# A change to a kernel

A Trainium2 kernel in raw Bass. Each change is traced through the code before it is run; then its result is given, and at the end why.

## The inputs

From the reference program:

~~~python
D_MODEL = 1024
BATCH = 1
SEQ = 512
DEPTH = 1
HGRN_HEADS = 8
HGRN_DK = 128
HGRN_DV = 128
HGRN_WIDTH = HGRN_HEADS * HGRN_DK
HGRN_CHUNK = 64
CONV_CH = D_MODEL // 2
CONV_WIDTH = 31
N_EXPERTS = 16
N_GROUPS = 4
EXPERTS_PER_GROUP = N_EXPERTS // N_GROUPS
TOP_K = 2
EXPERT_FF = 512
IN_COLS = 4 * HGRN_WIDTH + 2 * CONV_CH + 2 * D_MODEL
EPS = 1e-6
kernel_name = "hgrn2_conformer_gated_moe_adaln"
_drawn_inputs = setup_inputs
def setup_inputs(seed: int = 0) -> dict:
    key = jax.random.key(seed)
    ks = jax.random.split(key, 24)
    f32 = jnp.float32
    def nrm(k, shape, scale):
        return jax.random.normal(k, shape, f32) * scale
    H_DV = HGRN_HEADS * HGRN_DV
    return {
        "x": nrm(ks[0], (BATCH, SEQ, D_MODEL), 1.0),
        "c": nrm(ks[1], (BATCH, D_MODEL), 1.0),
        "w_ada": nrm(ks[2], (DEPTH, D_MODEL, 6 * D_MODEL), 0.5 * D_MODEL ** -0.5),
        "b_ada": nrm(ks[3], (DEPTH, 6 * D_MODEL), 0.02),
        "norm_mix_g": 1.0 + nrm(ks[4], (DEPTH, D_MODEL), 0.02),
        "w_in": nrm(ks[5], (DEPTH, D_MODEL, IN_COLS), D_MODEL ** -0.5),
        "hgrn_lb_logits": nrm(ks[6], (DEPTH, HGRN_WIDTH), 0.5),
        "hgrn_onorm_g": 1.0 + nrm(ks[7], (DEPTH, HGRN_HEADS, HGRN_DV), 0.02),
        "w_o_hgrn": nrm(ks[8], (DEPTH, H_DV, D_MODEL), H_DV ** -0.5),
        "conv_w": nrm(ks[9], (DEPTH, CONV_WIDTH, CONV_CH), CONV_WIDTH ** -0.5),
        "conv_b": nrm(ks[10], (DEPTH, CONV_CH), 0.02),
        "conv_ln_g": 1.0 + nrm(ks[11], (DEPTH, CONV_CH), 0.02),
        "conv_ln_b": nrm(ks[12], (DEPTH, CONV_CH), 0.02),
        "w_o_conv": nrm(ks[13], (DEPTH, CONV_CH, D_MODEL), CONV_CH ** -0.5),
        "w_out": nrm(ks[14], (DEPTH, D_MODEL, D_MODEL), D_MODEL ** -0.5),
        "norm_ffn_g": 1.0 + nrm(ks[15], (DEPTH, D_MODEL), 0.02),
        "w_router": nrm(ks[16], (D_MODEL, N_EXPERTS), D_MODEL ** -0.5),
        "router_bias": nrm(ks[17], (N_EXPERTS,), 0.01),
        "w_gate_e": nrm(ks[18], (DEPTH, N_EXPERTS, D_MODEL, EXPERT_FF), D_MODEL ** -0.5),
        "w_up_e": nrm(ks[19], (DEPTH, N_EXPERTS, D_MODEL, EXPERT_FF), D_MODEL ** -0.5),
        "w_down_e": nrm(ks[20], (DEPTH, N_EXPERTS, EXPERT_FF, D_MODEL), EXPERT_FF ** -0.5),
        "final_norm_g": 1.0 + nrm(ks[21], (D_MODEL,), 0.02),
    }
def setup_inputs(seed=0):
    import zlib
    import numpy as np
    out = dict(_drawn_inputs(seed))
    spreads = {}
    factors = {'norm_mix_g': 4.899,
     'hgrn_onorm_g': 22.958,
     'conv_b': 34.136,
     'conv_ln_g': 51.424,
     'conv_ln_b': 64.0,
     'final_norm_g': 7.608,
     'norm_ffn_g': 8.0,
     'router_bias': 8.0}
    for name, (base, spread) in spreads.items():
        noise = np.random.default_rng([zlib.crc32(name.encode()), seed]).standard_normal(out[name].shape)
        drawn = base * np.exp(spread * noise) if base else spread * noise
        out[name] = __import__('jax').numpy.asarray(drawn.astype(out[name].dtype))
    for name, factor in factors.items():
        out[name] = (out[name] * factor).astype(out[name].dtype)
    return out
~~~

## The kernel

This version passes the check below. Parts that the changes do not touch are left out, as marked.

~~~python
from contextlib import ExitStack
import concourse.bass as bass
from concourse import mybir
import numpy as np
F32 = mybir.dt.float32
F32R = mybir.dt.float32r
I32 = mybir.dt.int32
ACT = mybir.ActivationFunctionType
ALU = mybir.AluOpType
AX = mybir.AxisListType
P = 128
T = 512
D = 1024
KT = D // P
TT = T // P
# ... lines 16 to 19 left out
CT = CC // P
CW = 31
PADW = CW - 1
NE = 16
FF = 512
EPS = 1e-6
CHW = 256
NUNIT = QH * TT
NLEV = 7
NJ = 24
NPAIR = 2 * T
PADIDX = 1 << 14
C_C, C_BADA, C_GMIX, C_LB, C_ON = 0, 8, 24, 32, 40
C_CW, C_CB, C_LG, C_LB2, C_WR = 48, 48 + CT * CW, 52 + CT * CW, 56 + CT * CW, 60 + CT * CW
C_ALL = C_WR + KT * NE
# ... lines 35 to 42 stand in the diff
        chunks += [(k, 2 * qd + i) for k in ("fz", "q", "iv", "og") for i in range(2)]
    chunks += [("gb", i) for i in range(4)] + [("yb", i) for i in range(2)]
    for i in range(4):
        chunks += [("ga", i), ("ya", i)]
    chunks += [("wo", i) for i in range(4)]
    steps = []
    for n, (kind, i) in enumerate(chunks):
# ... lines 50 to 52 left out
def trunk_kernel(nc, xT, x, cols, consts, masks, w_ada, b_ada_row, w_in, w_o_hgrn, w_o_conv,
# ... lines 54 to 57 left out
    for s, (kind, tile, _, _) in enumerate(steps):
        at_step[(kind, tile)] = s
    tmp_no = {}
    for s, (kind, tile, _, _) in enumerate(steps):
        if kind in ("iv", "og", "ga"):
            tmp_no[s] = len(tmp_no)
    sigs = [s for s, (kind, _, _, _) in enumerate(steps) if kind in ("iv", "og")]
    tmp_no2 = {s: n for n, s in enumerate(sigs)}
    ctx = ExitStack()
    with ctx:
# ... lines 68 to 82 left out
        h_hi = at("h_hi", "HT", [P, KT, T], F32R)
        h_lo = at("h_lo", "HT", [P, KT, T], F32R, 16384)
# ... lines 85 to 107 left out
        xt_t = at("xt_t", "ON0", [P, KT, T])
        xsq = at("xsq", "CS", [P, KT, T])
        ada_c = at("ada_c", "UACC", [P, 8, CHW], F32, 4 * CT * (T + PADW))
        ada_w = [at(f"ada_w{i}", r, [P, KT, CHW]) for i, r in
                 enumerate(("F", "K", "Q", "V", "TOT", "OG", "DG", "ST"))]
# ... lines 113 to 115 left out
        m_hi = at("m_hi", "CS", [P, KT, T], F32R)
        m_lo = at("m_lo", "TOT", [P, KT, T], F32R)
        ada_acc = at("ada_acc", "UACC", [P, 4, D])
        ada_p = [at("ada_p0", "DG", [P, KT, CHW]), at("ada_p1", "ST", [P, KT, CHW])]
        rows = at("rows", "ON0", [P, 4, D])
        x2_t = at("x2_t", "Q", [P, TT, D])
        h2_t = at("h2_t", "F", [P, TT, D])
        h2T = at("h2T", "TOT", [P, KT, T])
        gffn = at("gffn", "TMP", [P, D])
        cols_t = at("cols_t", "COLS", [P, C_ALL])
# ... lines 126 to 129 left out
        sc_T = at("sc_T", "RST", [NE, T])
        mod1 = at("mod1", "SMALL", [P, 16])
        cact = at("cact", "SMALL", [P, 8], F32, 64)
        lbc = at("lbc", "SMALL", [P, 32], F32, 96)
        eps_c = at("eps_c", "SMALL", [P, 1], F32, 224)
        nst = at("nst", "SMALL", [P, 8], F32, 256)
        wsel = at("wsel", "SMALL", [P, 2, TT], F32, 288)
        jobs_i = at("jobs_i", "SMALL", [P, NJ + 8], I32, 320)
# ... lines 138 to 145 left out
        e_raw = [at(f"e_raw{c}", r, [P, 2048], F32, o) for c, (r, o) in
                 enumerate((("WRAW", 0), ("WRAW", 8192), ("DG", 0), ("ON0", 0), ("OG", 0), ("ST", 0)))]
        slot_at = (("HT", 0), ("HT", 16384), ("WS", 0), ("WS", 16384), ("UACC", 0), ("CS", 0))
        e_hi = [at(f"e_hi{c}", r, [P, 2048], F32R, o) for c, (r, o) in enumerate(slot_at)]
        e_lo = [at(f"e_lo{c}", r, [P, 2048], F32R, o + 8192) for c, (r, o) in enumerate(slot_at)]
# ... lines 151 to 158 left out
        gfin = at("gfin", "TMP", [P, D])
        fin = [at("fin0", "HT", [P, 2, D]), at("fin1", "HT", [P, 2, D], F32, 8192),
# ... lines 161 to 168 left out
        ha = ctx.enter_context(nc.psum_tensor("ha", [P, 4, 512], F32))
        ident = con_t[:, K_ID:K_ID + P]
        ones = con_t[:, K_ONE:K_ONE + P]
# ... lines 172 to 187 left out
        s_p0 = sem("pre_pe")
# ... lines 189 to 193 left out
        s_rdone = sem("x_normed")
        s_ac = sem("ada_first_accumulated")
        s_md = sem("ada_columns_done")
        s_lb = sem("lower_bounds_done")
        s_h32 = sem("h_float32")
        s_hh = sem("h_hi_done")
# ... lines 200 to 259 left out
        s_er = [sem(f"expert_raw{c}_loaded") for c in range(6)]
        s_hg = sem("gate_up_hi_done")
        s_lg2 = sem("gate_up_lo_done")
        s_hd = sem("down_hi_done")
        s_ld2 = sem("down_lo_done")
# ... lines 265 to 281 left out
        s_fl = [sem(f"final_loaded{i}") for i in range(TT)]
        s_gl = sem("final_gain_loaded")
        s_f1 = sem("final_first_added")
        s_f2 = sem("final_second_added")
        s_fr = sem("final_root_inverted")
        s_fo = sem("final_done")
        s_fa = sem("final_act")
        s_out = sem("out_written")
        block = ctx.enter_context(nc.Block())
        def evacuated(eng, s):
            eng.wait_ge(s_free[s % 2], s // 2 + 1)
        def tile_ready(eng, s):
            eng.wait_ge(s_tile, s + 1)
        last_step = {n: s for s, (_, _, n, _) in enumerate(steps)}
        def chunk_used(eng, n):
            eng.wait_ge(s_tile, last_step[n] + 1)
# ... lines 298 to 304 left out
        for qd in range(2):
# ... lines 306 to 308 left out
            for n, x_ in enumerate(("x1", "x2", "x3", "x4")):
# ... lines 310 to 332 left out
            if kind == "yb":
                return w_o_conv[0].rearrange("(k p) n -> p k n", p=P)[:, :, 512 * i:512 * (i + 1)]
            w = w_o_hgrn if kind == "ya" else w_out
            return w[0].rearrange("(k p) n -> p k n", p=P)[:, :, CHW * i:CHW * (i + 1)]
        def chunk_view(ap, n):
# ... lines 338 to 347 stand in the diff
        def _(sp):
            sp.dma_start(cols_t[:, :], cols).then_inc(s_par, 16)
# ... lines 350 to 356 stand in the diff
                    sp.dma_start(mask_t[:, :], masks).then_inc(s_par2, 16)
                if n >= 2:
                    sp.wait_ge(s_lo, n - 1)
                sp.dma_start(chunk_view(w_raw, n), chunk_source(n)).then_inc(s_raw[n % 2], 16)
                if n == gn - 1:
                    sp.wait_ge(s_az, 1)
                    sp.dma_start(ada_acc[0:1, :, :].rearrange("p a n -> p (a n)"), b_ada_row).then_inc(s_ab, 16)
                if chunks[n] == ("wo", 1):
                    sp.wait_ge(s_ml, KT)
                    sp.dma_start(gffn[:, :], g_ffn.broadcast_to([P, D])).then_inc(s_gf, 16)
                if chunks[n] == ("wo", 0):
                    chunk_used(sp, n - 1)
                    sp.dma_start(x2_t[:, :, :], x.rearrange("(a p) d -> p a d", p=P)).then_inc(s_x, 16)
            sp.wait_ge(s_lo, NCH)
            sp.wait_ge(s_aa, 16 * 8)
            for c in range(3):
                expert_load(sp, 0, c)
# ... lines 374 to 376 left out
            expert_load(sp, 0, 3)
            sp.wait_ge(s_n2, 1)
            sp.dma_start(gfin[:, :], g_final.broadcast_to([P, D])).then_inc(s_gl, 16)
            sp.wait_ge(s_lg, 1)
            expert_load(sp, 0, 4)
            sp.wait_ge(s_jb, 1)
            sp.wait_ge(s_ig, 1)
            expert_load(sp, 0, 5)
            sp.wait_ge(s_g, 16)
            e1 = sp.value_load(jobs_i[0:1, 1:2], min_val=0, max_val=NE - 1)
            for c in range(4):
# ... lines 388 to 402 stand in the diff
            sp.wait_ge(s_ys, 16 * before_last + 48)
            for tt in range(TT):
                sp.dma_start(fin[tt][:, :, :], y_dram.rearrange("(c a p) d -> a p c d", c=2, p=P)[tt]).then_inc(s_fl[tt], 16)
            for tt in range(TT):
                sp.wait_ge(s_fo, tt + 1)
                sp.dma_start(out[P * tt:P * (tt + 1), :], fin[tt][:, 0, :]).then_inc(s_out, 16)
            sp.wait_ge(s_out, 16 * TT)
        @block.tensor
        def _(pe):
# ... lines 412 to 414 left out
                return pe.matmul(outap, a_lo, b_hi, start=False, stop=last)
            pe.wait_ge(s_par, 16 * 2)
            for k in range(KT):
                pe.wait_ge(s_xsq, k + 1)
# ... lines 419 to 438 stand in the diff
                        evacuated(pe, at_step[("q", 4 * qd + h)])
                    pe.wait_ge(s_dg, 4 * qd + 4)
                    if qd == 0:
                        pe.wait_ge(s_sq0, 1)
                    for u in range(NUNIT):
                        mm = pe.matmul(pp[:, u:u + 1], dg_t[:, u // TT, P * (u % TT):P * (u % TT) + P],
                                       ones[:, 0:1], start=True, stop=True)
# ... lines 446 to 455 left out
                    h, c = u // TT, u % TT
                    mm = pe.matmul(pp[:, 64 * u:64 * u + 64], k_t[:, h, P * c:P * c + P],
                                   tblk(q_t[:, h, P * c:P * c + P], m, 1), start=True, stop=True)
                mm.then_inc(s_lvl, 1)
# ... lines 460 to 466 stand in the diff
                        for h in range(QH):
                            mm = pe.transpose(ha[:, c, P * h:P * h + P], k_t[:, h, P * c:P * c + P], ident)
                    mm.then_inc(s_x1, 1)
                elif what == "x2":
# ... lines 471 to 473 left out
                    for c in range(3):
                        for h in range(QH):
                            mm = pe.matmul(ha[:, c, P * h:P * h + P], kd_t[:, QH * c + h, :],
                                           v_t[:, c, DK * h:DK * h + DK], start=True, stop=True)
                    mm.then_inc(s_x2, 1)
                elif what == "x3":
# ... lines 480 to 482 left out
                    for h in range(QH):
                        for c in range(TT):
                            o = ha[:, h, P * c:P * c + P]
# ... lines 486 to 491 left out
                else:
                    pe.wait_ge(s_oc, 2 * (qd + 1))
                    for h in range(QH):
                        mm = pe.matmul(ha[:, h, :], mean_v, osq[:, h, :], start=True, stop=True)
# ... lines 496 to 506 left out
            def rows_part(n):
# ... lines 508 to 512 left out
                for b in range(4):
                    mm = pe.matmul(ha[:, b, :], ones, ada_acc[:, 2 * n + b // 2, 512 * (b % 2):512 * (b % 2) + 512],
                                   start=True, stop=True)
                mm.then_inc(s_ar, 1)
            for s, (kind, tile, n, t) in enumerate(steps):
# ... lines 518 to 523 left out
                if kind in ("iv", "wo"):
                    a_hi, a_lo = (h_hi, h_lo) if kind == "iv" else (m_hi, m_lo)
                    for j in range(2):
                        tk = slice(P * (2 * t + j), P * (2 * t + j) + P)
                        for k in range(KT):
                            if kind == "wo" and tile == 0 and j == 0:
                                pe.wait_ge(s_ml, k + 1)
                            mm = mm3(bank[:, CHW * j:CHW * (j + 1)], a_hi[:, k, tk], a_lo[:, k, tk],
                                     hi[:, k, :], lo[:, k, :], k == 0, k == KT - 1)
                else:
                    kk = CT if kind == "yb" else KT
                    for k in range(kk):
# ... lines 536 to 547 left out
                        mm = mm3(bank, hi[:, k, P * t:P * t + P], lo[:, k, P * t:P * t + P],
                                 b_hi, b_lo, k == 0, k == kk - 1)
# ... lines 550 to 590 left out
            for t2 in range(TT - 1):
                for tt in range(t2 + 1, TT):
                    pe.matmul(pp[:, 576 + NE * tt:576 + NE * tt + NE], ones, chosen[:, NE * t2:NE * t2 + NE],
                              start=False, stop=(t2 == TT - 2))
            pe.matmul(pp[:, 640:704], ones, chosen, start=True, stop=True).then_inc(s_rk, 1)
# ... lines 596 to 600 left out
            def tokens(i, first=False):
# ... lines 602 to 606 left out
                for k in range(KT):
                    mm = pe.transpose(pp[:, P * k:P * k + P], xg[:, P * k:P * k + P], ident)
                mm.then_inc(s_xp, 1)
            def half(i, c, ps):
                pe.wait_ge(s_lg2, 4 * i + c + 1)
                hi, lo = expert_view(e_hi[c], c), expert_view(e_lo[c], c)
                for k in range(4):
                    kk = 4 * (c % 2) + k
                    mm = mm3(ps, he_hi[:, P * kk:P * kk + P], he_lo[:, P * kk:P * kk + P],
                             hi[:, k, :], lo[:, k, :], kk == 0, kk == KT - 1)
# ... lines 617 to 628 left out
            def act_t(i, first=False):
# ... lines 630 to 632 left out
                for k in range(4):
                    mm = pe.transpose(ha[:, 0, P * k:P * k + P], a_t[:, P * k:P * k + P], ident)
                mm.then_inc(s_ad, 1)
            def down(i):
                pe.wait_ge(s_ael, i + 1)
                pe.wait_ge(s_y, i + 1)
                for c in (4, 5):
                    pe.wait_ge(s_ld2, 2 * i + c - 3)
                    hi, lo = expert_view(e_hi[c], c), expert_view(e_lo[c], c)
                    for k in range(2):
                        kk = 2 * (c - 4) + k
                        for b in range(2):
                            mm = mm3(ha[:, 1 + b, :], ae_hi[:, P * kk:P * kk + P], ae_lo[:, P * kk:P * kk + P],
                                     hi[:, k, 512 * b:512 * b + 512], lo[:, k, 512 * b:512 * b + 512],
                                     kk == 0, kk == 3)
# ... lines 648 to 655 left out
            before_last = pe.value_load(jobs_i[0:1, NJ:NJ + 1], min_val=14, max_val=21)
            with pe.Fori(2, before_last + 2) as i:
# ... lines 658 to 662 left out
            down(before_last)
            act_t(before_last + 1)
            down(before_last + 1)
        def raw_ready(eng, n):
            eng.wait_ge(s_raw[n % 2], 16 * (n // 2 + 1))
        def expert_raw(eng, j, c):
            eng.wait_ge(s_er[c], 16 * (j + 1))
            return e_raw[c]
        @block.scalar
        def _(act):
            act.wait_ge(s_par, 16 * 2)
            act.activation(cact[:, :], cols_t[:, C_C:C_C + 8], ACT.Sigmoid).then_inc(s_cs, 1)
            act.wait_ge(s_xt, 16)
            for k in range(KT):
                act.activation(xsq[:, k, :], xt_t[:, k, :], ACT.Square).then_inc(s_xsq, 1)
            act.wait_ge(s_eps, 1)
            act.wait_ge(s_p0, 1)
            act.activation(rst[:, :], pp[:, 0:T], ACT.Sqrt, bias=eps_c[:, 0:1]).then_inc(s_sq0, 1)
            def load_table(func, n):
                if n:
                    act.wait_ge(s_wm, n)
                act.activation(warm[:, :], eps_c[:, 0:1], func).then_inc(s_wm, 1)
            def split_hi(n):
                raw_ready(act, n)
                if n >= 2:
# ... lines 688 to 695 stand in the diff
            def evacuate(s, kind, tile, n, t):
                bank = proj[:, s % 2, :]
                if kind == "cb":
                    tile_ready(act, s)
                    act.activation(acc[:, tile, :], bank, ACT.Sigmoid).then_inc(s_free[s % 2], 1)
# ... lines 701 to 707 left out
                elif kind in ("iv", "og"):
                    tile_ready(act, s)
                    before = [q for q in tmp_no if tmp_no[q] == tmp_no[s] - 2]
                    if before:
                        evacuated(act, before[0])
# ... lines 713 to 735 left out
                elif kind == "wo":
# ... lines 737 to 739 left out
                    for j in range(2):
# ... lines 741 to 743 left out
                        act.activation(fsq[:, CHW * (q % 4):CHW * (q % 4) + CHW] if q % 8 < 4 else
                                       fsq2[:, CHW * (q % 4):CHW * (q % 4) + CHW],
                                       x2_t[:, tt, CHW * (tile // 2):CHW * (tile // 2) + CHW], ACT.Square,
# ... lines 747 to 752 left out
            def ada_load(g):
# ... lines 754 to 758 left out
                for pc in range(2):
                    col = 2 * D + CHW * (2 * (g // 2) + pc)
                    kk = slice(4 * (g % 2), 4 * (g % 2) + 4)
                    act.dma_start(ada_p[pc][:, kk, :], wa[:, kk, col:col + CHW]).then_inc(s_ap[g % 2], 16)
            def item(what):
                if what[0] == "x1":
                    act.wait_ge(s_x1, what[1] + 1)
                    act.activation(kd_t[:, :, :].rearrange("p a b -> p (a b)"),
                                   ha[:, 0:3, :].rearrange("p a b -> p (a b)"), ACT.Copy).then_inc(s_kd, 1)
                elif what[0] == "x3":
                    act.wait_ge(s_x3, what[1] + 1)
                    act.activation(o_t[:, :, :], ha[:, :, :], ACT.Copy).then_inc(s_oc, 1)
                    act.activation(osq[:, :, :], ha[:, :, :], ACT.Square).then_inc(s_oc, 1)
                elif what[0] == "x4":
                    act.wait_ge(s_x4, what[1] + 1)
                    act.activation(osq[:, :, :], ha[:, :, :], ACT.Sqrt, bias=eps_c[:, 0:1]).then_inc(s_rt, 1)
# ... lines 775 to 777 left out
                elif what == ("ln", 1):
                    act.wait_ge(s_l1, 2)
                    act.wait_ge(s_rdone, 2)
                    act.activation(rst[:, :], pp[:, 512:1024], ACT.Sqrt, bias=eps_c[:, 0:1]).then_inc(s_la, 1)
                    for ct in range(CT):
                        act.wait_ge(s_ld, 3 + ct)
                        act.activation(usq[:, ct, :], acc[:, ct, :], ACT.Identity,
                                       scale=cols_t[:, C_LG + ct:C_LG + ct + 1],
                                       bias=cols_t[:, C_LB2 + ct:C_LB2 + ct + 1]).then_inc(s_la, 1)
                        act.wait_ge(s_la, 3 + 2 * ct)
                        act.activation(acc[:, ct, :], usq[:, ct, :], ACT.Sigmoid).then_inc(s_la, 1)
                    for ct in range(CT):
                        act.wait_ge(s_cz, ct + 1)
                        if ct == 0:
                            act.wait_ge(s_p0, 1)
                        act.activation(cs_hi[:, ct, :], acc[:, ct, :], ACT.Copy).then_inc(s_ch, 1)
                elif what[0] == "row":
                    act.wait_ge(s_ar, what[1] + 1)
                    act.activation(rows[:, 2 * what[1]:2 * what[1] + 2, :].rearrange("p a (b n) -> p (a b) n", b=2),
                                   ha[:, :, :], ACT.Copy).then_inc(s_rw, 1)
            for s, (kind, tile, n, t) in enumerate(steps):
                if kind == "wo" and tile == 1:
                    load_table(ACT.Sqrt, 0)
# ... lines 801 to 811 left out
            act.activation(nst[:, 4:8], nst[:, 0:4], ACT.Sqrt, scale=1.0 / D, bias=eps_c[:, 0:1]).then_inc(s_xs, 1)
            load_table(ACT.Sigmoid, 1)
            def esplit(j, c, first=False):
                src = expert_raw(act, j, c)
                if not first:
                    act.wait_ge(s_eu[c], j)
                act.activation(e_hi[c][:, :], src[:, :], ACT.Copy).then_inc(s_hg if c < 4 else s_hd, 1)
            def h2T_copy(tt):
                act.wait_ge(s_h2p, tt + 1)
                act.activation(h2T[:, :, P * tt:P * tt + P],
                               ha[:, 2 * (tt % 2):2 * (tt % 2) + 2, :].rearrange("p a (k n) -> p (a k) n", n=P),
# ... lines 823 to 832 left out
            act.activation(sc_T[:, :], pp[0:NE, 0:T], ACT.Sigmoid).then_inc(s_sc, 1)
            load_table(ACT.Silu, 2)
# ... lines 835 to 847 left out
            def act_hi(i, first=False):
# ... lines 849 to 851 left out
                act.activation(ae_hi[:, :], ha[:, 0, :], ACT.Copy).then_inc(s_aeh, 1)
# ... lines 853 to 864 left out
            before_last = act.value_load(jobs_i[0:1, NJ:NJ + 1], min_val=14, max_val=21)
            body(1, True)
            with act.Fori(2, before_last + 2) as i:
                body(i)
            silu(before_last + 1)
# ... lines 870 to 875 stand in the diff
                    act.wait_ge(s_fa, 2 * tt - 1)
                act.activation(fsq[:, :], fin[tt][:, 1, :], ACT.Square, accum_out=nst[:, tt:tt + 1]).then_inc(s_fa, 1)
                act.wait_ge(s_fa, 2 * tt + 1)
                act.activation(nst[:, 4 + tt:5 + tt], nst[:, tt:tt + 1], ACT.Sqrt, scale=1.0 / D,
                               bias=eps_c[:, 0:1]).then_inc(s_fa, 1)
        @block.vector
        def _(dve):
# ... lines 883 to 885 left out
            dve.tensor_tensor(lbc[:, 0:8], cols_t[:, C_LB:C_LB + 8], cols_t[:, C_LB:C_LB + 8],
                              ALU.subtract).then_inc(s_lb, 1)
            dve.wait_ge(s_lb, 1)
            dve.tensor_scalar(lbc[:, 8:16], lbc[:, 0:8], 1.0, None, ALU.add).then_inc(s_lb, 1)
            dve.wait_ge(s_lb, 2)
            dve.tensor_tensor(lbc[:, 0:8], lbc[:, 8:16], lbc[:, 8:16], ALU.subtract).then_inc(s_lb, 1)
            dve.wait_ge(s_lb, 3)
            dve.tensor_scalar(lbc[:, 8:16], lbc[:, 0:8], -1.0, 1.0, ALU.mult, ALU.add).then_inc(s_lb, 1)
            dve.wait_ge(s_cs, 1)
            dve.tensor_tensor(cact[:, :], cact[:, :], cols_t[:, C_C:C_C + 8], ALU.mult).then_inc(s_ca, 1)
            def ada_first(idx):
                pc = ADA_DVE[idx]
                for k in range(KT):
                    if k == 0:
                        dve.wait_ge(s_ada[pc], 16)
                        ins = dve.tensor_scalar(ada_c[:, pc, :], ada_w[pc][:, k, :], cact[:, k:k + 1], None, ALU.mult)
                    else:
                        dve.wait_ge(s_ac, KT * idx + k)
                        ins = dve.scalar_tensor_tensor(ada_c[:, pc, :], ada_w[pc][:, k, :], cact[:, k:k + 1],
                                                       ada_c[:, pc, :], ALU.mult, ALU.add)
                    ins.then_inc(s_ac, 1)
            def split_lo(n):
                dve.wait_ge(s_hi, n + 1)
                raw_ready(dve, n)
                dve.tensor_tensor(w_lo[:, n % 2, :], w_raw[:, n % 2, :], w_hi[:, n % 2, :].bitcast(F32),
                                  ALU.subtract).then_inc(s_lo, 1)
            dve.wait_ge(s_ca, 1)
# ... lines 913 to 936 stand in the diff
                qd, h = tile // QH, tile % QH
                if kind == "ca":
                    evacuated(dve, at_step[("cb", tile)])
                    tile_ready(dve, s)
                    if tile == 0:
                        dve.wait_ge(s_pad, 1)
                    dve.tensor_tensor(u_t[:, tile, PADW:], bank, acc[:, tile, :], ALU.mult).then_inc(free, 1)
                elif kind == "fz":
                    evacuated(dve, s)
                    dve.tensor_scalar(f_t[:, h, :], f_t[:, h, :], lbc[:, 8 + tile:9 + tile],
                                      lbc[:, tile:tile + 1], ALU.mult, ALU.add).then_inc(s_fd, 1)
# ... lines 948 to 975 left out
                elif kind == "ya":
# ... lines 977 to 983 left out
                    dve.tensor_tensor(sl, sl, mb_t[tile // 4][:, tile % 4, :], ALU.add).then_inc(s_mp, 1)
                    if tile == 7:
                        merged_lo(7)
                elif kind == "wo":
# ... lines 988 to 998 left out
                    xs = x2_t[:, 2 * t:2 * t + 2, c0:c0 + CHW]
                    dve.tensor_tensor(xs, xs, r2, ALU.add).then_inc(s_x2d, 1)
                    if tile == 3:
                        dve.wait_ge(s_rw, 2)
                        dve.wait_ge(s_gf, 16)
                        dve.scalar_tensor_tensor(rows[:, 2, :], rows[:, 2, :], 1.0, gffn[:, :],
                                                 ALU.add, ALU.mult).then_inc(s_n2, 1)
                        dve.wait_ge(s_n2, 1)
                        dve.wait_ge(s_mp, KT)
                    for old in range(4) if tile == 3 else (tile,) if tile > 3 else ():
# ... lines 1009 to 1011 left out
                        dve.tensor_tensor(h2_t[:, ts, c1:c1 + CHW], x2_t[:, ts, c1:c1 + CHW],
# ... lines 1013 to 1015 left out
            def conv(upto):
                while conv_at[0] < min(upto, CW * CT):
                    i = conv_at[0]
                    w, ct = i // CT, i % CT
                    src = u_t[:, ct, w:w + T]
                    tap = cols_t[:, C_CW + CW * ct + w:C_CW + CW * ct + w + 1]
                    if w == 0:
                        evacuated(dve, at_step[("ca", ct)])
                        dve.tensor_scalar(acc[:, ct, :], src, tap, cols_t[:, C_CB + ct:C_CB + ct + 1],
                                          ALU.mult, ALU.add).then_inc(s_cv, 1)
                    else:
                        dve.wait_ge(s_cv, i - CT + 1)
                        dve.scalar_tensor_tensor(acc[:, ct, :], src, tap, acc[:, ct, :],
                                                 ALU.mult, ALU.add).then_inc(s_cv, 1)
                    conv_at[0] += 1
            def item(what):
# ... lines 1032 to 1039 left out
                elif what[0] == "lev":
# ... lines 1041 to 1044 left out
                    dst = st_t[:, :, :].rearrange("p u (b two m) -> p u b two m", two=2, m=m)[:, :, :, 1, :]
# ... lines 1046 to 1058 left out
                elif what[0] == "x2":
                    qd = what[1]
                    dve.wait_ge(s_x2, qd + 1)
                    dve.tensor_copy(ss_t[:, 0, :], ha[:, 0, :]).then_inc(s_ss, 1)
                    for c in (1, 2):
# ... lines 1064 to 1069 left out
                        dve.tensor_tensor(ss_t[:, c, :], ss_t[:, c, :], ha[:, c, :], ALU.add).then_inc(s_ss, 1)
                elif what == ("ln", 0):
                    dve.wait_ge(s_l1, 1)
                    dve.tensor_tensor(acc[:, :, :], acc[:, :, :],
                                      pp[:, 0:T].rearrange("p (o t) -> p o t", o=1).broadcast_to([P, CT, T]),
                                      ALU.subtract).then_inc(s_ld, 1)
                elif what == ("ln", 1):
                    dve.wait_ge(s_la, 2)
                    dve.reciprocal(rst[:, :], rst[:, :]).then_inc(s_ld, 1)
# ... lines 1079 to 1084 left out
                    for ct in range(CT):
                        dve.wait_ge(s_ch, ct + 1)
                        dve.tensor_tensor(cs_lo[:, ct, :], acc[:, ct, :], cs_hi[:, ct, :].bitcast(F32),
                                          ALU.subtract).then_inc(s_cl, 1)
            def o_norm(qd, h):
                dve.wait_ge(s_rt, qd + 1)
                dve.reciprocal(osq[:, h, :], osq[:, h, :]).then_inc(s_or, 1)
# ... lines 1092 to 1095 left out
            def o_lo(qd, h):
                dve.wait_ge(s_oh, QH * qd + h + 1)
                dve.tensor_tensor(on_lo[qd][:, h, :], o_t[:, h, :], on_hi[qd][:, h, :].bitcast(F32),
                                  ALU.subtract).then_inc(s_ol, 1)
            def ada_half(g):
                for k in range(4):
                    for pc in range(2):
                        col = CHW * (2 * (g // 2) + pc)
                        dst = ada_acc[:, col // D, col % D:col % D + CHW]
# ... lines 1105 to 1108 left out
                        if g % 2 or k:
                            dve.wait_ge(s_aa, 8 * g + 2 * k - 1 + pc)
                        kk = 4 * (g % 2) + k
                        dve.scalar_tensor_tensor(dst, ada_p[pc][:, kk, :], cact[:, kk:kk + 1], dst,
                                                 ALU.mult, ALU.add).then_inc(s_aa, 1)
            def merged_lo(tile):
                dve.wait_ge(s_mh, tile + 1)
                sl = tmp[:, tmp_no[at_step[("ga", tile)]] % 2, :]
                dve.tensor_tensor(m_lo[:, tile, :], sl, m_hi[:, tile, :].bitcast(F32), ALU.subtract).then_inc(s_ml, 1)
# ... lines 1118 to 1137 left out
            dve.tensor_reduce(nst[:, 0:4], nsq[:, :, :], AX.X, ALU.add).then_inc(s_nr, 1)
            dve.wait_ge(s_xs, 4 * TT + 1)
            dve.reciprocal(nst[:, 4:8], nst[:, 4:8]).then_inc(s_n2, 1)
            dve.wait_ge(s_n2, 2)
            dve.wait_ge(s_xg, 8)
            for tt in range(TT):
                dve.scalar_tensor_tensor(h2_t[:, tt, :], h2_t[:, tt, :], nst[:, 4 + tt:5 + tt], rows[:, 1, :],
                                         ALU.mult, ALU.add).then_inc(s_h2, 1)
            def elo(i, c, first=False):
                src = expert_raw(dve, i, c)
                dve.wait_ge(s_hg, 4 * i + c + 1)
                dve.tensor_tensor(e_lo[c][:, :], src[:, :], e_hi[c][:, :].bitcast(F32),
                                  ALU.subtract).then_inc(s_lg2, 1)
# ... lines 1151 to 1218 left out
            dve.tensor_tensor(r(20), r(13), r(14), ALU.add).then_inc(s_dv, 1)
# ... lines 1220 to 1224 left out
            go(dve.tensor_reduce(wsel[:, :, :].rearrange("p a b -> p (a b)"),
                                 rt[:, 15:17, :].rearrange("p c (a e) -> p (c a) e", e=NE), AX.X, ALU.add))
            settle()
            tt_(r(5, 48, 52), wsel[:, 0, :], wsel[:, 1, :], ALU.add)
            settle()
            go(dve.reciprocal(r(5, 52, 56), r(5, 48, 52)))
            settle()
            tt_(wsel[:, 0, :], wsel[:, 0, :], r(5, 52, 56), ALU.mult)
            tt_(wsel[:, 1, :], wsel[:, 1, :], r(5, 52, 56), ALU.mult)
# ... lines 1234 to 1236 left out
            go(dve.tensor_reduce(cnt, pp[:, 640:704].rearrange("p (a e) -> p e a", a=TT), AX.X, ALU.add))
            go(dve.tensor_copy(rank, pp[:, 576:640]))
            settle()
            go(dve.tensor_scalar(nb, cnt, float(P), 1.0, ALU.is_gt, ALU.add))
            go(dve.tensor_scalar(div, rank, float(P), None, ALU.is_ge))
            settle()
            for b in (2, 3):
                go(dve.scalar_tensor_tensor(nb, cnt, float(P * b), nb, ALU.is_gt, ALU.add))
                go(dve.scalar_tensor_tensor(div, rank, float(P * b), div, ALU.is_ge, ALU.add))
                settle()
            go(dve.tensor_tensor_scan(incl, nb, r(19, 0, 16), 0.0, ALU.add, ALU.add))
            go(dve.scalar_tensor_tensor(slot, div, float(-P), rank, ALU.mult, ALU.add))
            settle()
            tt_(start, incl, nb, ALU.subtract)
# ... lines 1251 to 1253 left out
            tt_(by_tt(job), by_tt(div), start_b.broadcast_to([P, TT, NE]), ALU.add)
            go(dve.tensor_reduce(r(18, 0, 8), rt[:, 25:27, :].rearrange("p c (a e) -> p (c a) e", e=NE), AX.X, ALU.add))
# ... lines 1256 to 1258 left out
            go(dve.tensor_reduce(r(18, 8, 16), rt[:, 15:17, :].rearrange("p c (a e) -> p (c a) e", e=NE), AX.X, ALU.add))
# ... lines 1260 to 1268 left out
            ge = rt[:, 21:27, :].rearrange("p a b -> p (a b)").rearrange("p (j e) -> p j e", e=NE)
            tt_(ge, io[:, 0:NJ].rearrange("p (j o) -> p j o", o=1).broadcast_to([P, NJ, NE]),
                start_b.broadcast_to([P, NJ, NE]), ALU.is_ge)
            settle()
            go(dve.tensor_reduce(r(19, 16, 16 + NJ), ge, AX.X, ALU.add))
            settle()
            go(dve.tensor_scalar(jobs_i[:, 0:NJ], r(19, 16, 16 + NJ), -1.0, None, ALU.add))
            settle()
            dve.tensor_scalar(jobs_i[:, NJ:NJ + 1], incl[:, NE - 1:NE], -2.0, None, ALU.add).then_inc(s_jb, 1)
# ... lines 1278 to 1280 left out
            go(dve.scalar_tensor_tensor(idx_s[:, :], pp[:, 704:704 + NJ], -1.0, r(27, 0, NJ), ALU.add, ALU.add))
            settle()
            dve.tensor_single_scalar(idx_g[:, :], idx_s[:, :], T - 1, ALU.bitwise_and).then_inc(s_ig, 1)
            dve.memset(nst[:, 0:1], 0.0).then_inc(s_y, 1)
            elo(0, 3)
            def tokens_lo(i):
                dve.wait_ge(s_heh, i + 1)
                dve.tensor_tensor(he_lo[:, :], pp[:, :], he_hi[:, :].bitcast(F32), ALU.subtract).then_inc(s_hel, 1)
# ... lines 1289 to 1294 left out
            def act_lo(i):
                dve.wait_ge(s_aeh, i + 1)
                dve.tensor_tensor(ae_lo[:, :], ha[:, 0, :], ae_hi[:, :].bitcast(F32), ALU.subtract).then_inc(s_ael, 1)
            def y_out(i):
                dve.wait_ge(s_eu[5], i + 1)
                dve.wait_ge(s_ys, 16 * (i + 1))
                dve.tensor_tensor(y_sb[:, :], ha[:, 1:3, :].rearrange("p a n -> p (a n)"), rows[:, 3, :],
# ... lines 1302 to 1310 left out
                    y_out(i - 2)
                act_lo(i - 1)
            tokens_lo(0)
            before_last = dve.value_load(jobs_i[0:1, NJ:NJ + 1], min_val=14, max_val=21)
            body(1, True)
# ... lines 1316 to 1339 stand in the diff
            pool.wait_ge(s_rdone0, 1)
            for half_ in range(2):
# ... lines 1342 to 1347 stand in the diff
                    pool.wait_ge(s_x2, 1)
                    pool.wait_ge(s_ss, 5)
                for l in range(1, NLEV + 1):
                    src = flat(tot[l - 1]).rearrange("p (b two) -> p b two", two=2)
                    if l > 1:
                        pool.wait_ge(s_tot, NLEV * qd + l - 1)
                    pool.tensor_tensor(flat(tot[l]).rearrange("p (b o) -> p b o", o=1), src[:, :, 0:1], src[:, :, 1:2],
                                       ALU.mult).then_inc(s_tot, 1)
            def split_lo(n):
                pool.wait_ge(s_hi, n + 1)
                raw_ready(pool, n)
                pool.wait_ge(s_lo, n)
                pool.tensor_tensor(w_lo[:, n % 2, :], w_raw[:, n % 2, :], w_hi[:, n % 2, :].bitcast(F32),
                                   ALU.subtract).then_inc(s_lo, 1)
            for s, (kind, tile, n, t) in enumerate(steps):
                if t == 0 and gn <= n + 1 < NCH:
                    split_lo(n + 1)
                if kind == "fz":
# ... lines 1366 to 1368 left out
                    pool.tensor_scalar(k_t[:, tile % QH, :], f_t[:, tile % QH, :], -1.0, 1.0,
                                       ALU.mult, ALU.add).then_inc(s_k, 1)
# ... lines 1371 to 1394 left out
            def gather(i, first=False):
# ... lines 1396 to 1398 left out
                pool.tensor_copy(gi[:, :], idx_g[:, bass.ds(i, 1)]).then_inc(s_gc, 1)
                pool.wait_ge(s_gc, i + 1)
                pool.wait_ge(s_sp[0], i + 1)
                pool.tensor_tensor(spacer[0][:, :], ones[:, 0:1], ones[:, 0:1], ALU.mult).then_inc(s_sp[0], 1)
                pool.indirect_dma_start(xg[:, :], None, h2_dram,
                                        bass.IndirectOffsetOnAxis(ap=gi[:, 0:1], axis=0)).then_inc(s_g, 16)
            def scatter(i):
                pool.wait_ge(s_ys, 16 * (i + 1))
                pool.tensor_copy(si[:, :], idx_s[:, bass.ds(i, 1)]).then_inc(s_yc, 1)
                pool.wait_ge(s_yc, i + 1)
                pool.wait_ge(s_y, i + 2)
                pool.wait_ge(s_sp[1], i + 1)
# ... lines 1411 to 1418 stand in the diff
                                       ALU.subtract).then_inc(s_ld2, 1)
            for sp_ in range(2):
                pool.tensor_tensor(spacer[sp_][:, :], ones[:, 0:1], ones[:, 0:1], ALU.mult).then_inc(s_sp[sp_], 1)
            pool.wait_ge(s_ig, 1)
            pool.wait_ge(s_h2w, 16 * TT)
            pool.wait_ge(s_h2p, TT)
            before_last = pool.value_load(jobs_i[0:1, NJ:NJ + 1], min_val=14, max_val=21)
            gather(0, True)
            gather(1)
            gather(2)
            down_lo(0)
            with pool.Fori(2, before_last + 2) as i:
# ... lines 1431 to 1437 stand in the diff
def kernel(**inputs):
    import concourse.bacc as _bacc
    from concourse.bass_utils import run_bass_kernel_spmd as _run
    a = {k: np.ascontiguousarray(v) for k, v in inputs.items()}
    def per_channel(v):
        return v.reshape(-1, P).T
    cols = np.concatenate([
# ... lines 1445 to 1448 left out
        a["w_router"].reshape(KT, P, NE).transpose(1, 0, 2).reshape(P, KT * NE)], axis=1)
    one = np.ones((P, P), np.float32)
# ... lines 1451 to 1462 left out
    feed = {
# ... lines 1464 to 1466 left out
        "router_bias": a["router_bias"].reshape(1, NE), "g_ffn": a["norm_ffn_g"].reshape(1, D),
# ... lines 1468 to 1482 left out
~~~

## The check

Each version is built for the chip and then run in the instruction-level simulator with its race detector on. The run must end, and the outputs must be finite and agree with the reference within bounds. A version can fail by a data race, a semaphore race, a deadlock, NaN or inf, wrong values, a read of memory that it has not written, or a refusal by the build. The simulator fills memory that was never written with NaN and refuses most reads of bytes that still belong to an earlier tile.

## Change 1, to the kernel above

~~~diff
--- before.py
+++ after.py
@@ -35,8 +35,7 @@
 K_ID, K_ONE, K_MD, K_MC, K_MV, K_TRI, K_IO = 0, 128, 256, 384, 512, 640, 768
 K_W4, K_VAL = K_IO + P, K_IO + P + 4
 K_ALL = K_VAL + 2 * TT
-ADA_DVE = (1, 3, 4, 6, 7)
-ADA_PE = (("whole", 0), ("whole", 2), ("sum", 1), ("whole", 5), ("sum", 3), ("sum", 4), ("sum", 6), ("sum", 7))
+ADA_DVE = (4, 1, 2, 3, 7)
 def plan():
     chunks = [("cb", i) for i in range(2)] + [("ca", i) for i in range(2)]
     for qd in range(2):
@@ -338,10 +337,13 @@
             return ap[:, n % 2, :].rearrange("p (k n) -> p k n", k=4 if chunks[n][0] == "yb" else 8)
         def expert_view(ap, c):
             return ap[:, :].rearrange("p (k n) -> p k n", k=2 if c >= 4 else 4)
-        def expert_load(eng, e, c):
+        def expert_load(eng, e, c, part=None):
             w, kk = (w_gate, 4) if c < 2 else (w_up, 4) if c < 4 else (w_down, 2)
             src = w[0].rearrange("e (k p) n -> p e k n", p=P)[:, bass.ds(e, 1), kk * (c % 2):kk * (c % 2) + kk, :]
-            eng.dma_start(e_raw[c][:, :].rearrange("p (o k n) -> p o k n", o=1, k=kk), src).then_inc(s_er[c], 16)
+            dst = e_raw[c][:, :].rearrange("p (o k n) -> p o k n", o=1, k=kk)
+            if part:
+                dst, src = dst[:, :, 0:1, 0:part], src[:, :, 0:1, 0:part]
+            eng.dma_start(dst, src).then_inc(s_er[c], 16)
         NCH = len(chunks)
         gn = chunks.index(("ga", 0))
         @block.sync
@@ -350,7 +352,7 @@
             sp.dma_start(con_t[:, :], consts).then_inc(s_par, 16)
             sp.dma_start(xt_t[:, :, :], xT.rearrange("(k p) t -> p k t", p=P)).then_inc(s_xt, 16)
             wa = w_ada[0].rearrange("(k p) n -> p k n", p=P)
-            for i in range(8):
+            for i in (0, 4, 1, 5, 2, 6, 3, 7):
                 sp.dma_start(ada_w[i][:, :, :], wa[:, :, CHW * i:CHW * (i + 1)]).then_inc(s_ada[i], 16)
             for n in range(NCH):
                 if n == 2:
@@ -388,15 +390,24 @@
                 sp.wait_ge(s_lg2, c + 1)
                 expert_load(sp, e1, c)
             before_last = sp.value_load(jobs_i[0:1, NJ:NJ + 1], min_val=14, max_val=21)
+            def raw_free(i, c):
+                if c < 4:
+                    sp.wait_ge(s_lg2, 4 * i + (c - 3))
+                else:
+                    sp.wait_ge(s_ld2, 2 * i + (c - 7))
             with sp.Fori(2, before_last + 2) as i:
                 e = sp.value_load(jobs_i[0:1, bass.ds(i, 1)], min_val=0, max_val=NE - 1)
                 ep = sp.value_load(jobs_i[0:1, bass.ds(i - 1, 1)], min_val=0, max_val=NE - 1)
-                for c in range(4):
-                    sp.wait_ge(s_lg2, 4 * i + (c - 3))
-                    expert_load(sp, e, c)
-                for c in (4, 5):
-                    sp.wait_ge(s_ld2, 2 * i + (c - 7))
-                    expert_load(sp, ep, c)
+                epp = sp.value_load(jobs_i[0:1, bass.ds(i - 2, 1)], min_val=0, max_val=NE - 1)
+                for chunks_, now, before in (((0, 1, 2, 3), e, ep), ((4, 5), ep, epp)):
+                    with sp.If(now == before):
+                        for c in chunks_:
+                            raw_free(i, c)
+                            expert_load(sp, now, c, 16)
+                    with sp.Else():
+                        for c in chunks_:
+                            raw_free(i, c)
+                            expert_load(sp, now, c)
             for c in (4, 5):
                 sp.wait_ge(s_ld2, 2 * before_last + (c - 3))
                 expert_load(sp, NE - 1, c)
@@ -419,20 +430,22 @@
                 mm = pe.matmul(pp[:, 0:T], mean_d, xsq[:, k, :], start=(k == 0), stop=(k == KT - 1))
             mm.then_inc(s_p0, 1)
             pe.wait_ge(s_ca, 1)
-            for kind, pc in ADA_PE:
-                if kind == "whole":
+            for pc in (0, 4, 5, 1, 6, 2, 3, 7):
+                if pc not in ADA_DVE:
                     pe.wait_ge(s_ada[pc], 16)
                 else:
                     pe.wait_ge(s_ac, KT * (ADA_DVE.index(pc) + 1))
                 for j in (2 * pc, 2 * pc + 1):
                     cs = slice(P * (j % 2), P * (j % 2) + P)
-                    if kind == "whole":
+                    dst = ha[:, pc % 4, 2 * (pc // 4) + j % 2:2 * (pc // 4) + j % 2 + 1]
+                    if pc not in ADA_DVE:
                         for k in range(KT):
-                            mm = pe.matmul(ha[:, 0, j:j + 1], ada_w[pc][:, k, cs], cact[:, k:k + 1],
+                            mm = pe.matmul(dst, ada_w[pc][:, k, cs], cact[:, k:k + 1],
                                            start=(k == 0), stop=(k == KT - 1))
                     else:
-                        mm = pe.matmul(ha[:, 0, j:j + 1], ada_c[:, pc, cs], ones[:, 0:1], start=True, stop=True)
-            mm.then_inc(s_p0, 1)
+                        mm = pe.matmul(dst, ada_c[:, pc, cs], ones[:, 0:1], start=True, stop=True)
+                if pc in (4, 1, 2, 7):
+                    mm.then_inc(s_p0, 1)
             def level(qd, l):
                 if l == 0:
                     for h in range(QH):
@@ -460,7 +473,7 @@
             def quad_part(what, qd):
                 if what == "x1":
                     pe.wait_ge(s_ku, NLEV * (qd + 1))
-                    pe.wait_ge(s_md, 2)
+                    pe.wait_ge(s_md, 12)
                     if qd:
                         pe.wait_ge(s_rt, 1)
                     for c in range(3):
@@ -688,8 +701,8 @@
                     chunk_used(act, n - 2)
                 act.activation(w_hi[:, n % 2, :], w_raw[:, n % 2, :], ACT.Copy).then_inc(s_hi, 1)
             split_hi(0)
-            act.wait_ge(s_md, 2)
             for k in range(KT):
+                act.wait_ge(s_md, 3 * (k // 2) + 3)
                 act.wait_ge(s_rdone, k // 4 + 1)
                 act.activation(h_hi[:, k, :], xt_t[:, k, :], ACT.Identity, scale=mod1[:, 8 + k:9 + k],
                                bias=mod1[:, k:k + 1]).then_inc(s_hh, 1)
@@ -870,6 +883,7 @@
             for c in (4, 5):
                 esplit(before_last + 1, c)
             act_hi(before_last + 1)
+            load_table(ACT.Sqrt, 3)
             for tt in range(TT):
                 act.wait_ge(s_f2, tt + 1)
                 if tt:
@@ -913,24 +927,33 @@
             ada_first(0)
             dve.wait_ge(s_sq0, 1)
             dve.reciprocal(rst[:, :], rst[:, :]).then_inc(s_rdone0, 1)
-            for i in range(1, 4):
-                ada_first(i)
-            split_lo(0)
-            ada_first(4)
-            dve.wait_ge(s_p0, 2)
-            dve.tensor_tensor(mod1[:, :], ha[:, 0, 0:16], cols_t[:, C_BADA:C_BADA + 16], ALU.add).then_inc(s_md, 1)
-            dve.wait_ge(s_md, 1)
-            dve.scalar_tensor_tensor(mod1[:, 8:16], mod1[:, 8:16], 1.0, cols_t[:, C_GMIX:C_GMIX + 8],
-                                     ALU.add, ALU.mult).then_inc(s_md, 1)
-            dve.wait_ge(s_md, 2)
-            for k in range(KT):
-                dve.wait_ge(s_rdone, k // 4 + 1)
+            def mod_columns(i):
+                dve.wait_ge(s_p0, i + 2)
+                for n, q in enumerate((2 * i, 8 + 2 * i)):
+                    dve.tensor_tensor(mod1[:, q:q + 2], ha[:, i, 2 * n:2 * n + 2], cols_t[:, C_BADA + q:C_BADA + q + 2],
+                                      ALU.add).then_inc(s_md, 1)
+                dve.wait_ge(s_md, 3 * i + 2)
+                dve.scalar_tensor_tensor(mod1[:, 8 + 2 * i:10 + 2 * i], mod1[:, 8 + 2 * i:10 + 2 * i], 1.0,
+                                         cols_t[:, C_GMIX + 2 * i:C_GMIX + 2 * i + 2],
+                                         ALU.add, ALU.mult).then_inc(s_md, 1)
+            def h_low(k):
+                dve.wait_ge(s_h32, k + 1)
                 dve.wait_ge(s_hh, k + 1)
-                dve.tensor_scalar(xt_t[:, k, :], xt_t[:, k, :], mod1[:, 8 + k:9 + k], mod1[:, k:k + 1],
-                                  ALU.mult, ALU.add).then_inc(s_h32, 1)
-                dve.wait_ge(s_h32, k + 1)
                 dve.tensor_tensor(h_lo[:, k, :], xt_t[:, k, :], h_hi[:, k, :].bitcast(F32),
                                   ALU.subtract).then_inc(s_hl, 1)
+            ada_first(1)
+            ada_first(2)
+            mod_columns(0)
+            ada_first(3)
+            mod_columns(1)
+            ada_first(4)
+            mod_columns(2)
+            split_lo(0)
+            h_low(0)
+            h_low(1)
+            mod_columns(3)
+            for k in range(2, KT):
+                h_low(k)
             def evacuate(s, kind, tile, n, t):
                 bank = proj[:, s % 2, :]
                 free = s_free[s % 2]
@@ -1316,24 +1339,30 @@
             with dve.Fori(2, before_last + 2) as i:
                 body(i)
             product(before_last + 1)
+            src = expert_raw(dve, before_last + 1, 4)
+            dve.wait_ge(s_hd, 2 * before_last + 3)
+            dve.wait_ge(s_ld2, 2 * before_last + 2)
+            dve.tensor_tensor(e_lo[4][:, :], src[:, :], e_hi[4][:, :].bitcast(F32), ALU.subtract).then_inc(s_ld2, 1)
             y_out(before_last)
             act_lo(before_last + 1)
             y_out(before_last + 1)
-            for tt in range(TT):
-                dve.wait_ge(s_fl[tt], 16)
-                dve.scalar_tensor_tensor(fin[tt][:, 0, :], fin[tt][:, 0, :], wsel[:, 0, tt:tt + 1], x2_t[:, tt, :],
-                                         ALU.mult, ALU.add).then_inc(s_f1, 1)
-                dve.wait_ge(s_f1, tt + 1)
-                dve.scalar_tensor_tensor(fin[tt][:, 1, :], fin[tt][:, 1, :], wsel[:, 1, tt:tt + 1], fin[tt][:, 0, :],
-                                         ALU.mult, ALU.add).then_inc(s_f2, 1)
             dve.wait_ge(s_gl, 16)
-            for tt in range(TT):
-                dve.wait_ge(s_fa, 2 * tt + 2)
-                dve.reciprocal(nst[:, 4 + tt:5 + tt], nst[:, 4 + tt:5 + tt]).then_inc(s_fr, 1)
-                dve.wait_ge(s_fr, tt + 1)
-                dve.wait_ge(s_f2, tt + 1)
-                dve.scalar_tensor_tensor(fin[tt][:, 0, :], fin[tt][:, 1, :], nst[:, 4 + tt:5 + tt], gfin[:, :],
-                                         ALU.mult, ALU.mult).then_inc(s_fo, 1)
+            for tt in range(TT + 1):
+                if tt < TT:
+                    dve.wait_ge(s_fl[tt], 16)
+                    dve.scalar_tensor_tensor(fin[tt][:, 0, :], fin[tt][:, 0, :], wsel[:, 0, tt:tt + 1], x2_t[:, tt, :],
+                                             ALU.mult, ALU.add).then_inc(s_f1, 1)
+                    dve.wait_ge(s_f1, tt + 1)
+                    dve.scalar_tensor_tensor(fin[tt][:, 1, :], fin[tt][:, 1, :], wsel[:, 1, tt:tt + 1], fin[tt][:, 0, :],
+                                             ALU.mult, ALU.add).then_inc(s_f2, 1)
+                if tt:
+                    q = tt - 1
+                    dve.wait_ge(s_fa, 2 * q + 2)
+                    dve.reciprocal(nst[:, 4 + q:5 + q], nst[:, 4 + q:5 + q]).then_inc(s_fr, 1)
+                    dve.wait_ge(s_fr, q + 1)
+                    dve.wait_ge(s_f2, q + 1)
+                    dve.scalar_tensor_tensor(fin[q][:, 0, :], fin[q][:, 1, :], nst[:, 4 + q:5 + q], gfin[:, :],
+                                             ALU.mult, ALU.mult).then_inc(s_fo, 1)
         @block.gpsimd
         def _(pool):
             pool.dma_start(rb_t[:, :], router_bias.broadcast_to([P, NE])).then_inc(s_ys, 16)
@@ -1342,6 +1371,12 @@
                 xs = xt_t[:, 4 * half_:4 * half_ + 4, :]
                 pool.tensor_tensor(xs, xs, rst[:, :].rearrange("p (o t) -> p o t", o=1).broadcast_to([P, 4, T]),
                                    ALU.mult).then_inc(s_rdone, 1)
+            for k in range(KT):
+                pool.wait_ge(s_rdone, k // 4 + 1)
+                pool.wait_ge(s_md, 3 * (k // 2) + 3)
+                pool.wait_ge(s_hh, k + 1)
+                pool.tensor_scalar(xt_t[:, k, :], xt_t[:, k, :], mod1[:, 8 + k:9 + k], mod1[:, k:k + 1],
+                                   ALU.mult, ALU.add).then_inc(s_h32, 1)
             def totals(qd):
                 pool.wait_ge(s_fd, 4 * qd + 4)
                 if qd:
@@ -1411,8 +1446,8 @@
                 pool.tensor_tensor(spacer[1][:, :], ones[:, 0:1], ones[:, 0:1], ALU.mult).then_inc(s_sp[1], 1)
                 pool.indirect_dma_start(y_dram, bass.IndirectOffsetOnAxis(ap=si[:, 0:1], axis=0), y_sb[:, :], None,
                                         bounds_check=NPAIR - 1, oob_is_err=False).then_inc(s_ys, 16)
-            def down_lo(j):
-                for c in (4, 5):
+            def down_lo(j, cs=(4, 5)):
+                for c in cs:
                     src = expert_raw(pool, j, c)
                     pool.wait_ge(s_hd, 2 * j + c - 3)
                     pool.tensor_tensor(e_lo[c][:, :], src[:, :], e_hi[c][:, :].bitcast(F32),
@@ -1431,7 +1466,8 @@
                 gather(i + 1)
                 down_lo(i - 1)
                 scatter(i - 2)
-            down_lo(before_last + 1)
+            pool.wait_ge(s_ld2, 2 * before_last + 3)
+            down_lo(before_last + 1, (5,))
             scatter(before_last)
             scatter(before_last + 1)
             pool.wait_ge(s_g, 16 * before_last + 48)
~~~

### Trace

1. The hunks, in order.
 - `ADA_DVE` becomes `(4, 1, 2, 3, 7)` and `ADA_PE` goes.
 - `expert_load` gains `part`: a 16-element slice of `e_raw[c]`, same `s_er[c]` increment of 16.
 - The `ada_w` loads on SP go out in a new order.
 - The SP loop gains `epp`, `raw_free`, and `If`/`Else` choosing a partial or a full load.
 - The PE writes the ada columns into four banks of `ha`, with four increments of `s_p0`.
 - `x1` waits for `s_md` 12.
 - ACT waits for `s_md` per column pair.
 - `load_table(ACT.Sqrt, 3)` is added (`warm`, `s_wm`).
 - DVE gets `mod_columns` and `h_low`; the in-place h step moves to Pool (`s_h32`).
 - The DVE tail splits expert chunk 4 of the last job and interleaves the final loops.
 - Pool's `down_lo` takes `cs`.

2. Ada columns on PE: does each pair land where it is read? The order is `(0, 4, 5, 1, 6, 2, 3, 7)`, with destination `ha[:, pc % 4, 2 * (pc // 4) + j % 2 ...]`. pc 0 takes bank 0 columns 0 and 1; pc 4 takes bank 0 columns 2 and 3; pc 5 and 1 fill bank 1; 6 and 2 bank 2; 3 and 7 bank 3. `mod_columns(i)` reads `ha[:, i, 0:2]` for q = 2i and `ha[:, i, 2:4]` for q = 8 + 2i. For i = 2 these are pc 2 (j = 4, 5) and pc 6 (j = 12, 13), matching mod1 columns 4, 5 and 12, 13.

3. Could a `start` in a shared bank spoil an earlier group? pc 0's columns are each accumulated over k = 0..7 to the end before the next column starts. The Trainium skill's PSUM page says the first matmul of a group clears bits over the bank, not data. No group is reopened, so finished columns survive.

4. Bank conflicts and counts. `s_p0` is 1 after the mean square, then 2 at pc 4, 3 at pc 1, 4 at pc 2, 5 at pc 7. `dve.wait_ge(s_p0, i + 2)` therefore meets the last write of bank i, while later PE writes go to banks i + 1 and up. The PSUM page's collision rule is kept. The next printed writer of `ha`, `x1`, waits for `s_md` 12, after all four reads.

5. Partial sums: PE waits for `s_ac` at `KT * (index + 1)`: pc 4 → 8, pc 1 → 16, pc 2 → 24, pc 3 → 32, pc 7 → 40. DVE produces them in that order, each accumulating op waiting on its own predecessor. pc 0, 5, 6 wait for `s_ada[pc]` and are read directly.

6. Does the new interleave deadlock? DVE runs firsts 0, 1, 2, then needs `s_p0` 2 (pc 0 and 4; satisfied by `s_ac` 8). First 3, then `s_p0` 3 (`s_ac` 16). First 4, then `s_p0` 4 (`s_ac` 24). `split_lo(0)` needs ACT's `split_hi(0)`, which needs only SP's chunk 0 load, issued without a wait. `h_low(0)` needs Pool's `s_h32` 1, which needs `s_md` 3 and `s_hh` 1; ACT gives `s_hh` 1 at `s_md` 3. `h_low(1)` is alike. `mod_columns(3)` needs `s_p0` 5 (`s_ac` 40), already available. k = 6 on ACT and Pool needs `s_md` 12, reached then. There is no cycle.

7. The in-place update: ACT reads `xt_t[:, k]` into `h_hi`, Pool waits for `s_hh` k + 1 before overwriting it, and DVE waits for `s_h32` k + 1 before subtracting. Pool's own earlier normalisation is covered by `s_rdone`. The scale op waits for `s_md` 3i + 2, and readers wait for 3i + 3. All Pool operands are SBUF, legal for it.

8. The `ada_w` regions F, K, Q, V, TOT, OG, DG, ST and `ada_c` inside UACC are reused later. Is the old `s_md` 2 guard lost? ACT's last wait is `s_md` 12, which implies `s_p0` 5, before it evacuates `cb` into `acc` or `fz` into F. Pool's first `k_t` and totals come after DVE's `s_fd`, and DVE has itself passed `s_p0` 5. Left-out lines that might still wait for `s_p0` 2 or `s_md` 2 are not visible; on the printed lines the guard holds.

9. Partial loads: does the raw buffer hold the same expert? For c < 4 at i = 2 it holds job 1, loaded in full with `e1`, and `before` is `ep`, job 1. For c = 4, 5 it holds job 0, loaded as expert 0, and `before` is `epp`, job 0. `nb` begins with `ALU.is_gt, ALU.add` of 1.0, so every expert has at least one job and job 0 is expert 0. At a middle trip i = 9, chunks 0..3 hold job 8 and chunks 4, 5 hold job 7, matching `ep` and `epp`. A run of equal jobs keeps full contents, since each partial load rewrites 16 identical values. The closing loads with `NE - 1` stay full.

10. Overwrite safety there: `raw_free` waits for `s_lg2` 4i + c − 3 (the split of job i − 1) or `s_ld2` 2i + c − 7 (job i − 2), as before. Both branches add 16 to `s_er[c]`, and the partial slices are both [P, 1, 1, 16], so consumer counts hold. That `==` on loaded values forms a runtime condition for `sp.If` cannot be settled from the printed lines; it remains a builder risk.

11. `s_ld2` now has two producers. Let b be `before_last`. Pool's `down_lo(0..b)` brings it to 2b + 2. DVE waits for 2b + 2, and its increment makes 2b + 3. Pool waits for 2b + 3, then chunk 5 makes 2b + 4. PE's `down(b + 1)` waits for 2b + 3 and 2b + 4. The increments are strictly ordered, so no wait can be met by the wrong one.

12. Data of the moved split: `s_er[4]` must reach 16(b + 2): one initial load, b in the loop, one final, so it does. `s_hd` 2b + 3 is ACT's `esplit(b + 1, 4)`, itself after `s_eu[4]` ≥ b + 1, so PE has finished with the old `e_lo[4]`.

13. Can that wait block `y_out(b)` for ever? It needs PE's `down(b)`, which needs `s_y` b + 1 (DVE's `y_out(b − 1)` in the last body) and `s_ld2` 2b + 2. Both precede. Pool's scatter(b − 1) also precedes its new wait, giving `s_ys` 16(b + 1). It resolves.

14. `load_table(ACT.Sqrt, 3)`: the three earlier loads make `s_wm` 3 before it, so its wait is met.

15. Final interleave: at tt = 1 DVE makes `s_f2` 2, then for q = 0 waits for `s_fa` 2, which ACT gives after `s_f2` 1. At tt = 4 only q = 3 runs, waiting for 8. ACT needs only `s_f2` tt + 1, always earlier. `nst` columns are distinct, and `s_fo` counts stay 1..4.

16. Weighing: no fault follows from the printed lines. The riskiest new access is the chunk 4 split on DVE with `s_ld2` shared, closed by `dve.wait_ge(s_ld2, 2 * before_last + 2)` and Pool's wait for 2b + 3. The remaining doubts are the builder's treatment of `sp.If(now == before)` and unseen waits on renumbered semaphores. The forecast is a pass.

Verdict before the run: it passes the check (chance of passing: 84 in 100).

### Result

The version passed the check.

## Why change 1 passed

A near version failed with a data race:

~~~text
PsumBankConflict: PSUM bank conflict (core 0): DVE READ(ha) and the earlier PE WRITE(ha) both use PSUM bank 4, partitions 0-31, and nothing orders them: the earlier instruction is PE instruction #55 and engine DVE is only synchronized with PE instructions through #26.
Prior Instruction I-552 :  PE Matmult out=[dt.float32@ha_set+13:[[2048, 128], [1, 1]]] in=[dt.float32@cact_111_set+2:[[8, 128], [1, 1]], dt.float32@ada_w6_86_set+640:[[2048, 128], [1, 128]]] start_tensor_calc=False stop_tensor_calc=False tile_size=(128, 128) tile_position=(0, 0) 
[cut]
~~~

From that version to this one:

~~~diff
--- before.py
+++ after.py
@@ -438,10 +438,11 @@
                 for j in (2 * pc, 2 * pc + 1):
                     cs = slice(P * (j % 2), P * (j % 2) + P)
+                    dst = ha[:, pc % 4, 2 * (pc // 4) + j % 2:2 * (pc // 4) + j % 2 + 1]
                     if pc not in ADA_DVE:
                         for k in range(KT):
-                            mm = pe.matmul(ha[:, 0, j:j + 1], ada_w[pc][:, k, cs], cact[:, k:k + 1],
+                            mm = pe.matmul(dst, ada_w[pc][:, k, cs], cact[:, k:k + 1],
                                            start=(k == 0), stop=(k == KT - 1))
                     else:
-                        mm = pe.matmul(ha[:, 0, j:j + 1], ada_c[:, pc, cs], ones[:, 0:1], start=True, stop=True)
+                        mm = pe.matmul(dst, ada_c[:, pc, cs], ones[:, 0:1], start=True, stop=True)
                 if pc in (4, 1, 2, 7):
                     mm.then_inc(s_p0, 1)
@@ -929,6 +930,6 @@
             def mod_columns(i):
                 dve.wait_ge(s_p0, i + 2)
-                for q in (2 * i, 8 + 2 * i):
-                    dve.tensor_tensor(mod1[:, q:q + 2], ha[:, 0, q:q + 2], cols_t[:, C_BADA + q:C_BADA + q + 2],
+                for n, q in enumerate((2 * i, 8 + 2 * i)):
+                    dve.tensor_tensor(mod1[:, q:q + 2], ha[:, i, 2 * n:2 * n + 2], cols_t[:, C_BADA + q:C_BADA + q + 2],
                                       ALU.add).then_inc(s_md, 1)
                 dve.wait_ge(s_md, 3 * i + 2)
~~~

The easiest place to break is DVE reading finished ada columns from `ha` while PE is still writing later ones.

The near version's message shows this. It wrote every column to `ha[:, 0, j:j + 1]`, and `mod_columns` read `ha[:, 0, q:q + 2]`. Counting matmuls gives 8 for the mean square, 16 for pc 0 and 2 for pc 4. So #26 carries the second `s_p0` increment, which `dve.wait_ge(s_p0, i + 2)` meets at i = 0. PE then adds 16 for pc 5, 2 for pc 1 and 8 for column 12. That makes #55 the k = 2 matmul of column 13, in agreement with `ha_set+13`, `cact_111_set+2` and `ada_w6_86_set+640`. The DVE read is likely the one in `mod_columns(0)`. The columns differ, but the bank is the same.

The rule is in both the message and the PSUM skill page: two engines need an order per bank and 32-partition quadrant, not per address.

Here `dst = ha[:, pc % 4, ...]` puts pc i and i + 4 in bank i of `ha`, and `mod_columns(i)` reads only `ha[:, i, ...]`. In the order `(0, 4, 5, 1, 6, 2, 3, 7)` bank i is complete at `s_p0` i + 2, and later ada writes go to higher banks.

The simulator pass settles nothing about the chip.

The trace in hindsight. Step 4 decided it: the increments after pc 4, 1, 2 and 7 make `s_p0` 2, 3, 4 and 5, each at the last write of its bank. Step 2's column map supports it.

The result settles step 16's doubt about `sp.If(now == before)`: the builder accepts it and the simulated run ends. It also settles, for the simulator, the doubt in steps 8 and 16 about unseen waits on the renumbered semaphores.

Step 8 on `k_t` and step 13 on the `s_y` increment rested on left-out lines.

To carry over. When one wait for a whole PSUM result is split into several earlier waits, check that no later TensorE write that nothing orders against an early read shares a bank and quadrant with it; disjoint columns are not enough.
